# A change to a kernel

A Trainium2 kernel in Tile for eight cores. Each change is traced through the code before it is run; then its result is given, and at the end why.

## The inputs

From the reference program:

~~~python
D_MODEL = 1024
BATCH = 1
SEQ = 256
DEPTH = 2
D_CONV_A = 512
CONV_A_WIDTH = 3
D_CONV_B = 512
CONV_B_WIDTH = 31
N_HEADS = 16
HEAD_DIM = 64
D_ATTN = N_HEADS * HEAD_DIM
BLOCK_Q = 128
N_GROUPS = 4
EXPERTS_PER_GROUP = 8
N_EXPERTS = N_GROUPS * EXPERTS_PER_GROUP
TOP_K = 2
D_EXPERT = 512
ROW_CHUNK = 256
LN_EPS = 1e-5
DEEPNORM_ALPHA = (2 * DEPTH) ** 0.25
DEEPNORM_BETA = (8 * DEPTH) ** -0.25
N_EVEN = (DEPTH + 1) // 2
N_ODD = DEPTH // 2
D_IN_EVEN = 3 * D_CONV_A + 2 * D_CONV_B
D_MIX_EVEN = D_CONV_A + D_CONV_B
kernel_name = "hybrid_conv_stickbreak_hmoe_deepnorm"
~~~

The reference program's inputs, by name, type and shape, before any split over the cores:

~~~text
x: bfloat16 [1, 256, 1024]
even_w_in: bfloat16 [1, 1024, 2560]
even_conv_a: bfloat16 [1, 3, 512]
even_conv_b_w: bfloat16 [1, 31, 512]
even_conv_b_bias: bfloat16 [1, 512]
even_norm_b_g: bfloat16 [1, 512]
even_norm_b_b: bfloat16 [1, 512]
even_w_out: bfloat16 [1, 1024, 1024]
odd_w_qkv: bfloat16 [1, 1024, 3072]
odd_w_o: bfloat16 [1, 1024, 1024]
ln_mix_g: bfloat16 [2, 1024]
ln_mix_b: bfloat16 [2, 1024]
ln_ffn_g: bfloat16 [2, 1024]
ln_ffn_b: bfloat16 [2, 1024]
router_group_w: bfloat16 [2, 1024, 4]
router_group_b: bfloat16 [2, 4]
router_expert_w: bfloat16 [2, 1024, 32]
router_expert_b: bfloat16 [2, 32]
expert_w_up: bfloat16 [2, 32, 1024, 1024]
expert_w_down: bfloat16 [2, 32, 512, 1024]
~~~

## The kernel

This version passes the check below.

~~~python
import concourse.bass as bass
from concourse import mybir
AX = ("core_a", "core_b", "hbm")
BF = mybir.dt.bfloat16
F32 = mybir.dt.float32
U32 = mybir.dt.uint32
ALU = mybir.AluOpType
ACTF = mybir.ActivationFunctionType
ALPHA = 4.0 ** 0.25
EPS = 1e-5
C = 48
HOLD = {"rs1": 51, "ag1": 57, "w1": 81}
def input_shard_spec():
    return {
        "even_conv_a": (None, None, AX),
        "even_conv_b_w": (None, None, AX),
        "even_conv_b_bias": (None, AX),
        "even_norm_b_g": (None, AX),
        "even_norm_b_b": (None, AX),
        "odd_w_o": (None, AX, None),
        "expert_w_up": (None, AX, None, None),
        "expert_w_down": (None, AX, None, None),
    }
def kernel(tc, ins, outs):
    nc = tc.nc
    SYNC = mybir.DependencyInfo(mybir.DependencyClass.Sync, mybir.DependencyReason.DATA)
    G = [list(range(8))]
    V, S, P, T = nc.vector, nc.scalar, nc.gpsimd, nc.tensor
    import contextlib
    es = contextlib.ExitStack()
    with es:
        es.enter_context(tc.manual_schedule(engines={mybir.EngineType.Activation, mybir.EngineType.PE, mybir.EngineType.DVE, mybir.EngineType.SP}))
        cpool = es.enter_context(tc.sbuf_pool(name="cpool", bufs=1))
        wpool = es.enter_context(tc.sbuf_pool(name="wpool", bufs=12))
        xpool = es.enter_context(tc.sbuf_pool(name="xpool", bufs=2))
        psA = es.enter_context(tc.psum_pool(name="psA", bufs=4))
        psU = es.enter_context(tc.psum_pool(name="psU", bufs=2))
        psD = es.enter_context(tc.psum_pool(name="psD", bufs=2))
        def table(name):
            d = S.preload_act_table_set(name)
            tc.keep_in_program_order(d)
        def ct(shape, dt, name):
            return cpool.tile(shape, dt, name=name)
        def tmp(shape, dt, name):
            return xpool.tile(shape, dt, name=name, tag="t1k", bufs=6)
        def bank(kind, dt=F32):
            n = 512 if dt == F32 else 1024
            if kind == "A":
                return psA.tile([128, n], dt, name="bankA")
            if kind == "U":
                return psU.tile([128, n], dt, name="bankU")
            return psD.tile([128, n], dt, name="bankD")
        def warm(n, kind="D"):
            ps = bank(kind)
            for _ in range(n):
                T.matmul(ps[:], zer[:, 0:128], zer[:], start=True, stop=True)
        zer = ct([128, 512], BF, "zer")
        V.memset(zer[:], 0.0)
        identf = ct([128, 128], F32, "identf")
        P.memset(identf[:], 0.0)
        P.affine_select(out=identf[:], in_=identf[:], compare_op=ALU.not_equal, fill=1.0, base=0,
                        pattern=[[-1, 128]], channel_multiplier=1)
        identb = ct([128, 128], BF, "identb")
        V.tensor_copy(identb[:], identf[:])
        ones = ct([128, 128], BF, "ones")
        V.memset(ones[:], 1.0)
        umask = ct([128, 128], BF, "umask")
        P.affine_select(out=umask[:], in_=ones[:], compare_op=ALU.is_gt, fill=0.0, base=0,
                        pattern=[[1, 128]], channel_multiplier=-1)
        x = ins["x"][0]
        xb = ct([128, 2, 1024], BF, "xb")
        prm = ct([37, 64], BF, "prm")
        nc.sync.dma_start(out=xb[:, 0, :], in_=x[0:128, :])
        nc.sync.dma_start(out=xb[:, 1, :], in_=x[128:256, :])
        nc.scalar.dma_start(out=prm[0:31, :], in_=ins["even_conv_b_w"][0])
        nc.scalar.dma_start(out=prm[31:34, :], in_=ins["even_conv_a"][0])
        nc.scalar.dma_start(out=prm[34:35, :], in_=ins["even_conv_b_bias"][:])
        nc.scalar.dma_start(out=prm[35:36, :], in_=ins["even_norm_b_g"][:])
        nc.scalar.dma_start(out=prm[36:37, :], in_=ins["even_norm_b_b"][:])
        table("silu_and_others")
        chunks = []
        def paced(out, in_, dist=4):
            d = nc.sync.dma_start(out=out, in_=in_)
            if len(chunks) >= dist:
                tc.add_manual_dep(d.ins, chunks[-dist].ins.name, SYNC, reason="pace")
            chunks.append(d)
        def hold(k, d):
            if k in HOLD:
                tc.add_manual_dep(chunks[HOLD[k]].ins, d.ins.name, SYNC, reason="hold")
        wup = {}
        wdn = {}
        def load_expert(l, e):
            src = ins["expert_w_up"][l, e].rearrange("(k p) n -> p k n", p=128)
            for hf in range(2):
                if (l, e, hf) == (0, 0, 0):
                    t = wfirst
                else:
                    t = wpool.tile([128, 4, 1024], BF, name="wch")
                for kk in range(4):
                    if (l, e, hf, kk) == (0, 0, 0, 0):
                        continue
                    paced(t[:, kk, :], src[:, 4 * hf + kk, :])
                wup[l, e, hf] = t
        def load_down(l, e):
            t = wpool.tile([128, 4, 1024], BF, name="wch")
            for kk in range(4):
                paced(t[:, kk, :], ins["expert_w_down"][l, e, 128 * kk:128 * kk + 128, :])
            wdn[l, e] = t
        def load_layer(l):
            for q in range(2):
                load_expert(l, 2 * q)
                load_expert(l, 2 * q + 1)
                load_down(l, 2 * q)
                load_down(l, 2 * q + 1)
        wfirst = wpool.tile([128, 4, 1024], BF, name="wch")
        paced(wfirst[:, 0, :], ins["expert_w_up"][0, 0, 0:128, :])
        pid = nc.sync.partition_id()
        pidv = nc.vector.partition_id()
        win = cpool.tile([128, 8, 7, 64], BF, name="win", tag="winq")
        win_src = ins["even_w_in"][0].rearrange("(k p) (s c) -> p k s c", p=128, c=512)
        for s, slot in ((4, 2), (3, 0), (1, 4), (2, 6), (0, 5)):
            nc.sync.dma_start(out=win[:, :, slot, :], in_=win_src[:, :, s, bass.ds(pid * 64, 64)])
        lnp = ct([4, 8, 256], BF, "lnp")
        for n, nm in enumerate(["ln_mix_g", "ln_mix_b", "ln_ffn_g", "ln_ffn_b"]):
            P.dma_start(out=lnp[:, 2 * n:2 * n + 2, :], in_=ins[nm].rearrange("l (j c) -> j l c", j=4))
        rgb = ct([8, 2, 128, 4], BF, "rgb")
        P.dma_start(out=rgb[:].rearrange("k l p n -> k l (p n)"), in_=ins["router_group_w"].rearrange("l (k p) n -> k l (p n)", p=128))
        reb = [wpool.tile([8, 128, 32], BF, name="wch") for l in range(2)]
        for l in range(2):
            P.dma_start(out=reb[l][:].rearrange("k p n -> k (p n)"), in_=ins["router_expert_w"][l].rearrange("(k p) n -> k (p n)", p=128))
        rbb = ct([1, 2, 36], BF, "rbb")
        P.dma_start(out=rbb[:, :, 0:4], in_=ins["router_group_b"][:, :].unsqueeze(0))
        P.dma_start(out=rbb[:, :, 4:36], in_=ins["router_expert_b"][:, :].unsqueeze(0))
        wout = ct([128, 1024], BF, "wout")
        wout_src = ins["even_w_out"][0].rearrange("(s r) n -> s r n", s=2)
        nc.sync.dma_start(out=wout[0:64, :], in_=wout_src[1, bass.ds(pid * 64, 64), :])
        nc.sync.dma_start(out=wout[64:128, :], in_=wout_src[0, bass.ds(pid * 64, 64), :])
        load_layer(0)
        wqkv = cpool.tile([128, 8, 3, 128], BF, name="wqkv", tag="winq")
        wqkv_src = ins["odd_w_qkv"][0].rearrange("(k p) (s c) -> p k s c", p=128, c=1024)
        for s in range(3):
            paced(wqkv[:, :, s, :], wqkv_src[:, :, s, bass.ds(pid * 128, 128)])
        wo = ct([128, 1024], BF, "wo")
        paced(wo[:], ins["odd_w_o"][0])
        load_layer(1)
        linc = ct([128, 128], BF, "linc")
        V.tensor_scalar(out=linc[:], in0=umask[:], scalar1=-1.0, scalar2=1.0, op0=ALU.mult, op1=ALU.add)
        mbig = ct([128, 128], BF, "mbig")
        V.tensor_scalar(out=mbig[:], in0=linc[:], scalar1=30000.0, scalar2=None, op0=ALU.mult)
        mneg = ct([128, 128], BF, "mneg")
        V.tensor_scalar(out=mneg[:], in0=linc[:], scalar1=-30000.0, scalar2=None, op0=ALU.mult)
        m16 = ct([128, 16], F32, "m16")
        V.tensor_reduce(out=m16[:], in_=identf[:].rearrange("p (r u) -> p u r", u=16), axis=mybir.AxisListType.X, op=ALU.add)
        sel = ct([128, 2, 32], BF, "sel")
        V.memset(sel[:], 0.0)
        for i in range(2):
            V.tensor_copy(sel[:, i, 16 * i:16 * i + 16], m16[:])
        m32 = ct([128, 32], F32, "m32")
        V.tensor_reduce(out=m32[:], in_=identf[:].rearrange("p (j t) -> p t j", t=32), axis=mybir.AxisListType.X, op=ALU.add)
        blk = ct([128, 1, 4, 32], F32, "blk")
        for n, sg in enumerate([1.0]):
            V.tensor_scalar(out=blk[:, n, :, :], in0=m32[:].unsqueeze(1).to_broadcast([128, 4, 32]),
                            scalar1=sg / 1024.0, scalar2=None, op0=ALU.mult)
        ej = ct([4, 4, 32], BF, "ej")
        V.tensor_copy(ej[:], identf[0:4, 0:4].unsqueeze(2).to_broadcast([4, 4, 32]))
        iotaC = ct([128, C], F32, "iotaC")
        P.iota(iotaC[:], pattern=[[1, C]], base=-1000, channel_multiplier=0, allow_small_or_imprecise_dtypes=True)
        iota32 = ct([32, 32], F32, "iota32")
        P.iota(iota32[:], pattern=[[1, 32]], base=0, channel_multiplier=0, allow_small_or_imprecise_dtypes=True)
        onef = ct([1, 32], F32, "onef")
        V.memset(onef[:], 1.0)
        mhalf = ct([128, 2], F32, "mhalf")
        V.memset(mhalf[:], -0.5)
        r_st = ct([128, 8, 4], F32, "r_st")
        r_rs = [[ct([128, 2, 512], BF, "r_rs%d%d" % (n, hf)) for hf in range(2)] for n in range(2)] * 2
        r_ag = [ct([128, 8, 256], BF, "r_ag%d" % n) for n in range(2)] * 2
        r_w = [ct([128, 2, 4], F32, "r_w%d" % n) for n in range(2)]
        allr = [r_st[:]] + [t[:] for t in r_rs[0] + r_rs[1] + r_ag[:2] + r_w]
        with tc.collective(replica_groups=G, shared_outs=allr, sems=16) as cc:
            nsem = [0]
            def xchg(dst, src, **kw):
                k = nsem[0]
                nsem[0] += 1
                inc = cc.remote_dma_broadcast_einops(dst, src, remote_sem=cc.sems[k], **kw)
                cc.wait_inc(cc.sems[k], inc, acquire=[dst])
            def rs(n, send, hf):
                xchg(r_rs[n][hf][:].rearrange("p i d -> p (i d)"), send[:].rearrange("p i d -> p (i d)"),
                     rearrange="R (S u) f -> S (R u) f", sizes={"u": 16})
            def ag(n, src):
                xchg(r_ag[n][:], src[:], repeat="R (q u) c -> S (R u) q c", sizes={"q": 8, "u": 16})
            def agt(xn):
                ps = bank("U", BF)
                for h in range(2):
                    T.transpose(ps[:, 128 * h:128 * h + 128], xn[:, 128 * h:128 * h + 128], identb[:])
                xnT = ct([128, 256], BF, "xnT")
                hold("ag1", V.tensor_copy(xnT[:], ps[:, 0:256]))
                xchg(r_ag[1][:], xnT[:], repeat="R p f -> S p R f")
            def sum_partials(n):
                ps = bank("U")
                for j in range(4):
                    for i in range(2):
                        T.matmul(ps[32 * j:32 * j + 32, 0:256], sel[:, i, :], r_rs[n][j // 2][:, i, 256 * (j % 2):256 * (j % 2) + 256],
                                 start=(i == 0), stop=(i == 1), tile_position=(0, 32 * j))
                return ps
            def deepnorm(ps, resid, gi, tag, last=False, l=None, w1=2):
                z = tmp([128, 256], F32, "z" + tag)
                st = ct([128, 2], F32, "st" + tag)
                V.scalar_tensor_tensor(out=z[:], in0=resid[:], scalar=ALPHA, in1=ps[:, 0:256], op0=ALU.mult, op1=ALU.add,
                                       accum_out=st[:, 0:1])
                junk = tmp([128, 256], F32, "jk" + tag)
                S.activation(out=junk[:], in_=z[:], func=ACTF.Square, accum_out=st[:, 1:2])
                if l is not None:
                    tp = bank("U")
                    for h in range(2):
                        T.transpose(tp[:, 128 * h:128 * h + 128], z[:, 128 * h:128 * h + 128], identf[:])
                    zt = tmp([128, 2, 128], F32, "zt" + tag)
                    S.copy(zt[:].rearrange("p h t -> p (h t)"), tp[:, 0:256])
                if l is None:
                    warm(w1)
                pst = bank("U")
                T.matmul(pst[:, 0:2], blk[:, 0].rearrange("p j t -> p (j t)"), st[:], start=True, stop=True)
                ms = ct([128, 2], F32, "ms" + tag)
                V.tensor_copy(ms[:], pst[:, 0:2])
                var = ct([128, 1], F32, "var" + tag)
                V.scalar_tensor_tensor(out=var[:], in0=ms[:, 0:1], scalar=ms[:, 0:1], in1=ms[:, 1:2], op0=ALU.mult, op1=ALU.subtract)
                lv = ct([128, 1], F32, "lv" + tag)
                S.activation(out=lv[:], in_=var[:], func=ACTF.Ln, bias=EPS, scale=-1.0)
                rstd = ct([128, 1], F32, "rstd" + tag)
                S.activation(out=rstd[:], in_=lv[:], func=ACTF.Exp, scale=-0.5)
                t1 = tmp([128, 256], F32, "t1" + tag)
                V.scalar_tensor_tensor(out=t1[:], in0=z[:], scalar=ms[:, 0:1], in1=lnv[:, gi], op0=ALU.subtract, op1=ALU.mult)
                xn = ct([128, 256], BF, "xn" + tag)
                V.scalar_tensor_tensor(out=xn[:], in0=t1[:], scalar=rstd[:], in1=lnv[:, gi + 2], op0=ALU.mult, op1=ALU.add)
                if l is not None:
                    lp = bank("U")
                    for h in range(2):
                        for j in range(4):
                            T.matmul(lp[0:32, 0:36], zt[:, h, 32 * j:32 * j + 32], rws[:, 2 * j + h, l, :],
                                     start=(h == 0 and j == 0), stop=(h == 1 and j == 3))
                    router(l, lp, ms, rstd, xn)
                xf = None
                if not last:
                    xf = ct([128, 256], F32, "xf" + tag)
                    V.scalar_tensor_tensor(out=xf[:], in0=t1[:], scalar=rstd[:], in1=lnv[:, gi + 2], op0=ALU.mult, op1=ALU.add)
                return xn, xf
            def router(l, lp, ms, rstd, xn):
                tg = "r%d" % l
                ag(2 * l, xn)
                lt = ct([32, 36], F32, "lt" + tg)
                V.scalar_tensor_tensor(out=lt[:], in0=sW[:, l, :], scalar=ms[0:32, 0:1], in1=lp[0:32, 0:36], op0=ALU.mult, op1=ALU.add)
                lg = ct([32, 36], F32, "lg" + tg)
                V.scalar_tensor_tensor(out=lg[:], in0=lt[:], scalar=rstd[0:32], in1=cW[:, l, :], op0=ALU.mult, op1=ALU.add)
                gm = ct([32, 1], F32, "gm" + tg)
                V.tensor_reduce(out=gm[:], in_=lg[:, 0:4], axis=mybir.AxisListType.X, op=ALU.max)
                pen = ct([32, 4], F32, "pen" + tg)
                V.tensor_scalar(out=pen[:], in0=lg[:, 0:4], scalar1=gm[:], scalar2=-1e30, op0=ALU.is_lt, op1=ALU.mult)
                em = ct([32, 4, 8], F32, "em" + tg)
                V.tensor_tensor(out=em[:], in0=lg[:, 4:36].rearrange("p (g e) -> p g e", g=4),
                                in1=pen[:].unsqueeze(2).to_broadcast([32, 4, 8]), op=ALU.add)
                gs = ct([32, 4], F32, "gs" + tg)
                V.tensor_scalar(out=gs[:], in0=lg[:, 0:4], scalar1=gm[:], scalar2=None, op0=ALU.subtract)
                ge = ct([32, 4], F32, "ge" + tg)
                gsum = ct([32, 1], F32, "gsum" + tg)
                S.activation(out=ge[:], in_=gs[:], func=ACTF.Exp, accum_out=gsum[:])
                emf = em[:].rearrange("p g e -> p (g e)")
                e8 = ct([32, 8], F32, "e8" + tg)
                V.max(out=e8[:], in_=emf)
                es_ = ct([32, 32], F32, "es" + tg)
                V.tensor_scalar(out=es_[:], in0=emf, scalar1=e8[:, 0:1], scalar2=None, op0=ALU.subtract)
                pe = ct([32, 32], F32, "pe" + tg)
                S.activation(out=pe[:], in_=es_[:], func=ACTF.Exp)
                table("silu_and_others")
                ws = ct([32, 32], F32, "ws" + tg)
                s2 = ct([32, 1], F32, "s2" + tg)
                V.scalar_tensor_tensor(out=ws[:], in0=emf, scalar=e8[:, 1:2], in1=pe[:], op0=ALU.is_ge, op1=ALU.mult, accum_out=s2[:])
                den = ct([32, 1], F32, "den" + tg)
                V.tensor_tensor(out=den[:], in0=s2[:], in1=gsum[:], op=ALU.mult)
                rec = ct([32, 1], F32, "rec" + tg)
                V.reciprocal(out=rec[:], in_=den[:])
                wg = ct([32, 32], F32, "wg" + tg)
                hold("w%d" % l, V.tensor_scalar(out=wg[:], in0=ws[:], scalar1=rec[:], scalar2=None, op0=ALU.mult))
                xchg(r_w[l][:], wg[:], rearrange="R (i u) (S e) -> S (R u) i e", sizes={"u": 16, "e": 4, "i": 2, "S": 8})
                if l == 0:
                    prep0(1)
                    prep2(2)
                    prep2(3)
                    prep3(1, P)
                    prep4(1)
                else:
                    warm(8)
            def evac(dst, src, k):
                if k % 2 == 0:
                    return V.tensor_copy(dst, src)
                return S.copy(dst, src)
            def moe(l, xa):
                tg = "m%d" % l
                wl = r_w[l]
                wlf = wl[:].rearrange("p i e -> p (i e)")
                mask = ct([128, 8], BF, "mask" + tg)
                V.tensor_scalar(out=mask[:], in0=wlf, scalar1=0.0, scalar2=None, op0=ALU.is_gt)
                pp = bank("U")
                T.matmul(pp[:, 0:8], umask[:], mask[:], start=True, stop=True, skip_group_check=True)
                T.matmul(pp[:, 4:8], ones[:], mask[:, 0:4], start=False, stop=True, skip_group_check=True)
                posm = ct([128, 8], F32, "posm" + tg)
                V.scalar_tensor_tensor(out=posm[:], in0=mask[:], scalar=-1000.0, in1=pp[:, 0:8], op0=ALU.mult, op1=ALU.add)
                sm = xpool.tile([128, 8, C], BF, name="sm", bufs=1)
                sw = xpool.tile([128, 8, C], BF, name="sw", bufs=1)
                smv = sm[:].rearrange("p (i q b) c -> p q i b c", i=2, q=2)
                posv = posm[:].rearrange("p (i q b) -> p q i b", i=2, q=2)
                for q in range(2):
                    for i in range(2):
                        V.tensor_tensor(out=smv[:, q, i], in0=iotaC[:].unsqueeze(1).to_broadcast([128, 2, C]),
                                        in1=posv[:, q, i].unsqueeze(2).to_broadcast([128, 2, C]), op=ALU.is_equal)
                P.tensor_tensor(out=sw[:], in0=sm[:], in1=wlf.unsqueeze(2).to_broadcast([128, 8, C]), op=ALU.mult)
                xg = []
                for q in range(2):
                    t = xpool.tile([128, 8, 2 * C], BF, name="xg")
                    for hf in range(2):
                        ps = bank("A")
                        for kk in range(4):
                            k = 4 * hf + kk
                            j, h = k // 2, k % 2
                            for i in range(2):
                                T.matmul(ps[:, 2 * C * kk:2 * C * kk + 2 * C], xa[:, 2 * j + i, 128 * h:128 * h + 128],
                                         sm[:, 4 * i + 2 * q:4 * i + 2 * q + 2, :].rearrange("p e c -> p (e c)"),
                                         start=(i == 0), stop=(i == 1))
                        evac(t[:, 4 * hf:4 * hf + 4, :].rearrange("p k c -> p (k c)"), ps[:, 0:8 * C], hf)
                    xg.append(t)
                swt = []
                def selt(q):
                    ps = bank("U", BF)
                    for i in range(2):
                        T.transpose(ps[0:2 * C, 128 * i:128 * i + 128],
                                    sw[:, 4 * i + 2 * q:4 * i + 2 * q + 2, :].rearrange("p e c -> p (e c)"), identb[:])
                    t = xpool.tile([2 * C, 2, 128], BF, name="swt")
                    V.tensor_copy(t[:].rearrange("p i t -> p (i t)"), ps[0:2 * C, 0:256])
                    swt.append(t)
                hs = {}
                ups = {}
                def up(e, hf):
                    q, b = e // 2, e % 2
                    if hf == 0:
                        ups[e] = bank("U")
                    ps = ups[e]
                    w = wup[l, e, hf]
                    for m in range(8):
                        for kk in range(4):
                            T.matmul(ps[:, C * m:C * m + C], w[:, kk, 128 * m:128 * m + 128],
                                     xg[q][:, 4 * hf + kk, C * b:C * b + C], start=(hf == 0 and m == 0 and kk == 0),
                                     stop=(hf == 1 and kk == 3), skip_group_check=True)
                    if hf == 1:
                        sg = xpool.tile([128, 4 * C], F32, name="sg")
                        S.activation(out=sg[:], in_=ps[:, 0:4 * C], func=ACTF.Silu)
                        h = xpool.tile([128, 4, C], BF, name="h", bufs=3)
                        V.tensor_tensor(out=h[:].rearrange("p f c -> p (f c)"), in0=sg[:], in1=ps[:, 4 * C:8 * C], op=ALU.mult)
                        hs[e] = h
                dn = {}
                def down(e):
                    q, b = e // 2, e % 2
                    if b == 0:
                        dn[q] = [bank("D"), bank("D")]
                    w = wdn[l, e]
                    for fk in range(4):
                        for dk in range(8):
                            ps = dn[q][dk // 4]
                            o = 2 * C * (dk % 4) + C * b
                            T.matmul(ps[:, o:o + C], w[:, fk, 128 * dk:128 * dk + 128], hs[e][:, fk, :],
                                     start=(b == 0 and fk == 0 and dk % 4 == 0), stop=(fk == 3), skip_group_check=True)
                        if e == 3 and fk < 3:
                            warm(1, "U")
                def ytev(q):
                    t = xpool.tile([128, 8, 2 * C], BF, name="yt")
                    for hf in range(2):
                        evac(t[:, 4 * hf:4 * hf + 4, :].rearrange("p k c -> p (k c)"), dn[q][hf][:, 0:8 * C], hf)
                    return t
                def ytr(t, kind):
                    y = xpool.tile([2 * C, 2, 512], BF, name="y")
                    for n in range(2):
                        ps = bank(kind, BF)
                        for dk in range(4):
                            T.transpose(ps[0:2 * C, 128 * dk:128 * dk + 128], t[:, 4 * n + dk, :], identb[:])
                        evac(y[:, n, :], ps[0:2 * C, 0:512], n)
                    return y
                acc = []
                def comb(q, y, n):
                    for i in range(2):
                        T.matmul(acc[i][n][:], swt[q][:, i, :], y[:, n, :], start=(q == 0), stop=(q == 1))
                up(0, 0)
                up(0, 1)
                selt(0)
                selt(1)
                up(1, 0)
                up(1, 1)
                down(0)
                up(2, 0)
                up(2, 1)
                down(1)
                yt0 = ytev(0)
                up(3, 0)
                y0 = ytr(yt0, "D")
                up(3, 1)
                acc += [[bank("A") for n in range(2)] for i in range(2)]
                down(2)
                down(3)
                yt1 = ytev(1)
                comb(0, y0, 0)
                y1 = ytr(yt1, "U")
                comb(0, y0, 1)
                for n in range(2):
                    comb(1, y1, n)
                    send = xpool.tile([128, 2, 512], BF, name="send")
                    for i in range(2):
                        d = evac(send[:, i, :], acc[i][n][:], i)
                    rs(2 * l + 1, send, n)
                if l == 0:
                    hold("rs1", d)
            warm(7)
            xT = ct([128, 8, 256], BF, "xT")
            for g in range(4):
                ps = bank("A", BF)
                for kk in range(2):
                    k = 2 * g + kk
                    for a in range(2):
                        T.transpose(ps[:, 256 * kk + 128 * a:256 * kk + 128 * a + 128], xb[:, a, 128 * k:128 * k + 128], identb[:])
                evac(xT[:, 2 * g:2 * g + 2, :].rearrange("p k t -> p (k t)"), ps[:, 0:512], g)
                if g % 2 == 0:
                    V.tensor_copy(win[:, :, 3 - g, :], win[:, :, 2 - g, :])
            prm_ps = bank("A")
            prmd = ct([37, 2, 64], BF, "prmd")
            V.tensor_copy(prmd[:], prm[:].unsqueeze(1).to_broadcast([37, 2, 64]))
            T.matmul(prm_ps[:, 0:37], prmd[:].rearrange("p s c -> p (s c)"), identb[0:37, 0:37], start=True, stop=True)
            prmT = ct([128, 38], F32, "prmT")
            V.memset(prmT[:], 0.0)
            V.tensor_copy(prmT[:, 0:37], prm_ps[:, 0:37])
            halfw = ct([128, 31], F32, "halfw")
            V.tensor_scalar(out=halfw[:], in0=prmT[:, 0:31], scalar1=0.5, scalar2=None, op0=ALU.mult)
            dg = ct([128, 16, 64], BF, "dg")
            V.memset(dg[64:128, 15, :], 0.0)
            V.tensor_tensor(out=dg[0:64], in0=identb[0:64, 0:64].unsqueeze(1).to_broadcast([64, 16, 64]),
                            in1=halfw[0:64, 0:31:2].unsqueeze(2).to_broadcast([64, 16, 64]), op=ALU.mult)
            V.tensor_tensor(out=dg[64:128, 0:15], in0=identb[64:128, 64:128].unsqueeze(1).to_broadcast([64, 15, 64]),
                            in1=halfw[64:128, 1:31:2].unsqueeze(2).to_broadcast([64, 15, 64]), op=ALU.mult)
            dga = ct([64, 3, 64], BF, "dga")
            V.tensor_tensor(out=dga[:], in0=identb[0:64, 0:64].unsqueeze(1).to_broadcast([64, 3, 64]),
                            in1=prmT[0:64, 31:34].unsqueeze(2).to_broadcast([64, 3, 64]), op=ALU.mult)
            selb = ct([37, 128], BF, "selb")
            V.tensor_copy(selb[:], identb[0:37, 34:35].to_broadcast([37, 128]))
            pv = bank("A")
            pa = bank("A")
            for s, col in ((2, 256), (0, 0)):
                for k in range(8):
                    T.matmul(pv[:, col:col + 256], win[:, k, s:s + 2, :].rearrange("p s c -> p (s c)"), xT[:, k, :],
                             start=(k == 0), stop=(k == 7))
            for k in range(8):
                T.matmul(pa[0:64, 256:512], win[:, k, 6, :], xT[:, k, :], start=(k == 0), stop=(k == 7))
            for k in range(8):
                T.matmul(pa[:, 0:256], win[:, k, 4:6, :].rearrange("p s c -> p (s c)"), xT[:, k, :], start=(k == 0), stop=(k == 7))
            g2 = ct([128, 288], BF, "g2")
            V.memset(g2[:], 0.0)
            th = tmp([128, 256], F32, "th")
            S.activation(out=th[:], in_=pv[:, 256:512], func=ACTF.Tanh, scale=0.5)
            V.scalar_tensor_tensor(out=g2[0:64, 30:286], in0=th[0:64], scalar=1.0, in1=pv[0:64, 0:256], op0=ALU.add, op1=ALU.mult)
            V.scalar_tensor_tensor(out=g2[64:128, 29:285], in0=th[64:128], scalar=1.0, in1=pv[64:128, 0:256], op0=ALU.add, op1=ALU.mult)
            p2 = ct([64, 258], BF, "p2")
            V.memset(p2[:, 0:2], 0.0)
            av = tmp([64, 256], F32, "av")
            S.copy(av[:], pa[0:64, 256:512])
            V.tensor_tensor(out=p2[:, 2:258], in0=av[:], in1=pa[0:64, 0:256], op=ALU.mult)
            ab = ct([128, 256], F32, "ab")
            S.copy(ab[64:128], pa[64:128, 0:256])
            pc = bank("A")
            for i in range(2):
                for kk in range(16):
                    T.matmul(pc[:, 64 * i:64 * i + 64], g2[:, 2 * kk + 128 * i:2 * kk + 128 * i + 128], dg[:, kk, :],
                             start=(kk == 0), stop=False)
                T.matmul(pc[:, 64 * i:64 * i + 64], selb[:], prm[:], start=False, stop=True)
            st0 = ct([128, 4], F32, "st0")
            V.tensor_reduce(out=st0[:, 0:2], in_=pc[:, 0:128].rearrange("p (i c) -> p i c", i=2), axis=mybir.AxisListType.X, op=ALU.add)
            sqj = tmp([128, 256], F32, "sqj")
            for i in range(2):
                S.activation(out=sqj[:, 64 * i:64 * i + 64], in_=pc[:, 64 * i:64 * i + 64], func=ACTF.Square, accum_out=st0[:, 2 + i:3 + i])
            gbt = ct([128, 2, 64], F32, "gbt")
            V.tensor_copy(gbt[:].rearrange("p i c -> p (i c)"), pc[:, 0:128])
            xchg(r_st[:], st0[:], repeat="R p c -> S p R c")
            pca = bank("A")
            for kk in range(3):
                T.matmul(pca[64:128, 0:256], dga[:, kk, :], p2[:, kk:kk + 256], start=(kk == 0), stop=(kk == 2),
                         tile_position=(0, 64))
            yT = ct([128, 256], BF, "yT")
            V.tensor_tensor(out=yT[64:128], in0=ab[64:128], in1=pca[64:128, 0:256], op=ALU.mult)
            lnv = ct([128, 8, 256], BF, "lnv")
            xres = ct([128, 256], F32, "xres0")
            own = ct([128, 2, 32], BF, "own")
            V.memset(own[:], 0.0)
            for i in range(2):
                V.tensor_copy(own[:, i, 16 * i:16 * i + 16], identb[:, bass.ds(pidv * 16, 16)])
            rwf = ct([128, 2, 8, 36], F32, "rwf")
            rbf = ct([1, 2, 36], F32, "rbf")
            P.tensor_copy(rbf[:], rbb[:])
            onesf = ct([128, 32], F32, "onesf")
            P.memset(onesf[:], 1.0)
            gcol = ct([128, 4, 4, 2], F32, "gcol")
            rws = ct([128, 8, 2, 36], F32, "rws")
            bbc = ct([128, 2, 8, 32], F32, "bbc")
            sW = ct([32, 2, 36], F32, "sW")
            cW = ct([32, 2, 36], F32, "cW")
            def prep0(l):
                ps = bank("D")
                for n in range(36):
                    src = rgb[:, l, :, n] if n < 4 else reb[l][:, :, n - 4]
                    T.matmul(ps[:, 8 * n:8 * n + 8], src, identb[0:8, 0:8], start=True, stop=True)
                S.copy(rwf[:, l], ps[:, 0:288].rearrange("p (n k) -> p k n", k=8))
            def prep1():
                ps = bank("D")
                for v in range(4):
                    for h in range(2):
                        T.matmul(ps[:, 8 * v + 4 * h:8 * v + 4 * h + 4], lnp[:, v, 128 * h:128 * h + 128], identb[0:4, 0:4],
                                 start=True, stop=True)
                S.copy(gcol[:].rearrange("p v j h -> p v h j"), ps[:, 0:32].rearrange("p (v h j) -> p v h j", v=4, h=2))
                ps = bank("D")
                for i in range(2):
                    for j in range(4):
                        T.matmul(ps[32 * j:32 * j + 32, 0:256], own[:, i, :], xb[:, i, 256 * j:256 * j + 256],
                                 start=(i == 0), stop=(i == 1), tile_position=(0, 32 * j))
                S.copy(xres[:], ps[:, 0:256])
            def prep2(n):
                ps = bank("D")
                T.matmul(ps[:], ej[:].rearrange("p j t -> p (j t)"),
                         lnp[:, 2 * n:2 * n + 2, :].rearrange("p a c -> p (a c)"), start=True, stop=True)
                S.copy(lnv[:, 2 * n:2 * n + 2, :].rearrange("p a c -> p (a c)"), ps[:])
            def prep3(l, eng):
                eng.tensor_tensor(out=rws[:, :, l, :], in0=rwf[:, l], in1=gcol[:, l].rearrange("p j h -> p (j h)").unsqueeze(2).to_broadcast([128, 8, 36]), op=ALU.mult)
                eng.tensor_copy(bbc[:, l], gcol[:, 2 + l].rearrange("p j h -> p (j h)").unsqueeze(2).to_broadcast([128, 8, 32]))
            def prep4(l):
                ps = bank("D")
                for k in range(8):
                    T.matmul(ps[0:32, 0:36], onesf[:], rws[:, k, l, :], start=(k == 0), stop=(k == 7))
                T.matmul(ps[0:32, 36:72], onef[:], rbf[:, l, :], start=True, stop=False)
                for k in range(8):
                    T.matmul(ps[0:32, 36:72], bbc[:, l, k, :], rwf[:, l, k, :], start=False, stop=(k == 7))
                S.activation(out=sW[:, l, :], in_=ps[0:32, 0:36], func=ACTF.Copy, scale=-1.0)
                S.copy(cW[:, l, :], ps[0:32, 36:72])
            prep0(0)
            prep1()
            prep2(0)
            prep2(1)
            tot = ct([128, 4], F32, "tot0")
            V.tensor_reduce(out=tot[:], in_=r_st[:].rearrange("p r c -> p c r"), axis=mybir.AxisListType.X, op=ALU.add)
            mb = ct([128, 4], F32, "mb")
            V.tensor_scalar(out=mb[:], in0=tot[:], scalar1=1.0 / 512.0, scalar2=None, op0=ALU.mult)
            msq = ct([128, 2], F32, "msq")
            V.tensor_tensor(out=msq[:], in0=mb[:, 0:2], in1=mb[:, 0:2], op=ALU.mult)
            vb = ct([128, 2], F32, "vb")
            V.scalar_tensor_tensor(out=vb[:], in0=mb[:, 2:4], scalar=EPS, in1=msq[:], op0=ALU.add, op1=ALU.subtract)
            rsb = ct([128, 2], F32, "rsb")
            P.tensor_tensor(out=rsb[:], in0=vb[:], in1=mhalf[:], op=ALU.pow)
            nb = ct([128, 2, 64], BF, "nb")
            for i in range(2):
                V.tensor_scalar(out=nb[:, i, :], in0=gbt[:, i, :], scalar1=mb[:, i:i + 1], scalar2=rsb[:, i:i + 1],
                                op0=ALU.subtract, op1=ALU.mult)
            pnb = bank("A", BF)
            for i in range(2):
                T.transpose(pnb[0:64, 128 * i:128 * i + 128], nb[:, i, :], identb[:])
            S.activation(out=yT[0:64], in_=pnb[0:64, 0:256], func=ACTF.Silu, scale=prmT[0:64, 35:36], bias=prmT[0:64, 36:37])
            def project(k, oT, w):
                for n in range(2):
                    send = xpool.tile([128, 2, 512], BF, name="send")
                    for i in range(2):
                        ps = bank("A")
                        T.matmul(ps[:], oT[:, 128 * i:128 * i + 128], w[:, 512 * n:512 * n + 512], start=True, stop=True)
                        d = evac(send[:, i, :], ps[:], i)
                    rs(k, send, n)
                hold("rs%d" % k, d)
            prep3(0, V)
            project(0, yT, wout)
            table("natural_log_exp_and_others")
            prep4(0)
            xn, xf = deepnorm(sum_partials(0), xres, 0, "a", l=0)
            moe(0, r_ag[0])
            warm(8)
            table("natural_log_exp_and_others")
            xn, xf2 = deepnorm(sum_partials(1), xf, 4, "b")
            agt(xn)
            warm(10)
            xT2 = r_ag[1][:].rearrange("p r (h j i u) -> p h j i r u", h=2, j=4, i=2)
            pq = bank("A")
            for k in range(8):
                T.matmul(pq[:, 0:256], wqkv[:, k, 0, :], xT2[:, k % 2, k // 2], start=(k == 0), stop=(k == 7))
            pk = bank("A")
            for k in range(8):
                T.matmul(pk[:, 0:256], wqkv[:, k, 1, :], xT2[:, k % 2, k // 2], start=(k == 0), stop=(k == 7))
            qT = ct([128, 256], BF, "qT")
            S.activation(out=qT[:], in_=pq[:, 0:256], func=ACTF.Copy, scale=0.125)
            kT = ct([128, 256], BF, "kT")
            V.tensor_copy(kT[:], pk[:, 0:256])
            kN = ct([128, 256], BF, "kN")
            V.tensor_scalar(out=kN[:], in0=kT[:], scalar1=-1.0, scalar2=None, op0=ALU.mult)
            po = bank("U")
            zs, sps, prs = [], [], []
            for h in range(2):
                r = slice(64 * h, 64 * h + 64)
                pz = bank("A")
                T.matmul(pz[:, 0:256], kT[r, 0:128], qT[r, :], start=True, stop=True, skip_group_check=True)
                T.matmul(pz[:, 256:384], kT[r, 128:256], qT[r, 128:256], start=False, stop=True, skip_group_check=True)
                T.matmul(pz[:, 0:128], identb[:], mneg[:], start=False, stop=True, skip_group_check=True)
                T.matmul(pz[:, 256:384], identb[:], mneg[:], start=False, stop=True, skip_group_check=True)
                zs.append(pz)
            pvv = bank("D")
            for k in range(8):
                T.matmul(pvv[:, 0:256], wqkv[:, k, 2, :], xT2[:, k % 2, k // 2], start=(k == 0), stop=(k == 7))
            vT = ct([128, 256], BF, "vT")
            V.tensor_copy(vT[:], pvv[:, 0:256])
            vt = ct([128, 2, 128], BF, "vt")
            for h in range(2):
                r = slice(64 * h, 64 * h + 64)
                pr = bank("A")
                T.matmul(pr[:, 0:256], kN[r, 0:128], qT[r, :], start=True, stop=True, skip_group_check=True)
                T.matmul(pr[:, 256:384], kN[r, 128:256], qT[r, 128:256], start=False, stop=True, skip_group_check=True)
                T.matmul(pr[:, 0:128], identb[:], mbig[:], start=False, stop=True, skip_group_check=True)
                T.matmul(pr[:, 256:384], identb[:], mbig[:], start=False, stop=True, skip_group_check=True)
                prs.append(pr)
            warm(3)
            pvt = bank("U", BF)
            for a in range(2):
                T.transpose(pvt[:, 128 * a:128 * a + 128], vT[:, 128 * a:128 * a + 128], identb[:])
            azs, sps, ats = [], [], []
            for h in range(2):
                az = xpool.tile([128, 384], F32, name="az")
                S.activation(out=az[:], in_=zs[h][:, 0:384], func=ACTF.Abs)
                azs.append(az)
            for h in range(2):
                S.activation(out=azs[h][:], in_=azs[h][:], func=ACTF.Exp, scale=-1.0)
            for h in range(2):
                S.activation(out=azs[h][:], in_=azs[h][:], func=ACTF.Ln, bias=1.0)
                sp = xpool.tile([128, 384], BF, name="sp")
                V.scalar_tensor_tensor(out=sp[:], in0=zs[h][:, 0:384], scalar=0.0, in1=azs[h][:], op0=ALU.max, op1=ALU.add)
                sps.append(sp)
            V.tensor_copy(vt[:].rearrange("p a d -> p (a d)"), pvt[:, 0:256])
            for h in range(2):
                sp = sps[h]
                pr = prs[h]
                T.matmul(pr[:, 0:256], linc[:], sp[:, 0:256], start=False, stop=True, skip_group_check=True)
                T.matmul(pr[:, 128:256], ones[:], sp[:, 256:384], start=False, stop=True, skip_group_check=True)
                T.matmul(pr[:, 256:384], linc[:], sp[:, 256:384], start=False, stop=True, skip_group_check=True)
                at = xpool.tile([128, 384], BF, name="at")
                S.activation(out=at[:], in_=pr[:, 0:384], func=ACTF.Exp, scale=-1.0)
                ats.append(at)
                warm(1)
            for h in range(2):
                r = slice(64 * h, 64 * h + 64)
                at = ats[h]
                T.matmul(po[r, 0:256], vt[:, 0, r], at[:, 0:256], start=True, stop=True, tile_position=(0, 64 * h), skip_group_check=True)
                T.matmul(po[r, 128:256], vt[:, 1, r], at[:, 256:384], start=False, stop=True, tile_position=(0, 64 * h), skip_group_check=True)
            oT = ct([128, 256], BF, "oT")
            V.tensor_copy(oT[:], po[:, 0:256])
            project(2, oT, wo)
            warm(8)
            xn, xf3 = deepnorm(sum_partials(2), xf2, 1, "c", l=1)
            moe(1, r_ag[2])
            warm(5)
            table("natural_log_exp_and_others")
            xn, _ = deepnorm(sum_partials(3), xf3, 5, "d", last=True)
            fin = r_ag[3][:].rearrange("p (j i) c -> p j i c", i=2)
            ov = outs[0][0].rearrange("(i p) (j c) -> p j i c", i=2, j=4)
            for hf in range(2):
                xchg(r_ag[3][:, 4 * hf:4 * hf + 4, :], xn[64 * hf:64 * hf + 64, :], repeat="R (q u) c -> S (R u) q c", sizes={"q": 4, "u": 16})
                for i in range(2):
                    (nc.sync if i == 0 else nc.scalar).dma_start(out=ov[:, 2 * hf:2 * hf + 2, i], in_=fin[:, 2 * hf:2 * hf + 2, i])
~~~

## The check

Each version is built for the chip and then run in the instruction-level simulator with its race detector on. The run must end, and the outputs must be finite and agree with the reference within bounds. A version can fail by a data race, a semaphore race, a deadlock, NaN or inf, wrong values, a read of memory that it has not written, or a refusal by the build. The simulator fills memory that was never written with NaN and refuses most reads of bytes that still belong to an earlier tile. Tile gives a tile its slot at its first write; tiles of one tag take their slots in the order in which the code first writes them, while other ready work may be reordered; a deadlock over slots is found when the kernel is built.

## Change 1, to the kernel above

~~~diff
--- before.py
+++ after.py
@@ -142,7 +142,6 @@
             paced(wqkv[:, :, s, :], wqkv_src[:, :, s, bass.ds(pid * 128, 128)])
         wo = ct([128, 1024], BF, "wo")
         paced(wo[:], ins["odd_w_o"][0])
-        load_layer(1)
         linc = ct([128, 128], BF, "linc")
         V.tensor_scalar(out=linc[:], in0=umask[:], scalar1=-1.0, scalar2=1.0, op0=ALU.mult, op1=ALU.add)
         mbig = ct([128, 128], BF, "mbig")
@@ -385,12 +384,20 @@
                 def comb(q, y, n):
                     for i in range(2):
                         T.matmul(acc[i][n][:], swt[q][:, i, :], y[:, n, :], start=(q == 0), stop=(q == 1))
+                cnti = ct([1, 1], mybir.dt.int32, "cnti" + tg)
+                V.memset(cnti[:], 0)
+                rv = nc.values_load(cnti[0:1, 0:1], engines=[mybir.EngineType.PE, mybir.EngineType.Activation, mybir.EngineType.DVE, mybir.EngineType.Pool, mybir.EngineType.SP], min_val=0, max_val=4096)
                 up(0, 0)
                 up(0, 1)
                 selt(0)
                 selt(1)
                 up(1, 0)
                 up(1, 1)
+                dum = ct([128, 16], F32, "dum" + tg)
+                with tc.If(rv > 0):
+                    V.tensor_copy(dum[:], identf[:, 0:16])
+                if l == 0:
+                    load_layer(1)
                 down(0)
                 up(2, 0)
                 up(2, 1)
~~~

### Trace

1. The diff, hunk by hunk.
   - Hunk 1 removes `load_layer(1)` after `paced(wo[:], ...)`. It touches `chunks`, the SP queue and tag "wch".
   - Hunk 2a adds `cnti` ([1,1] int32), a DVE memset, and `nc.values_load` on PE, Activation, DVE, Pool and SP.
   - Hunk 2b adds `dum` ([128,16] F32) and `tc.If(rv > 0)` around one DVE copy, after `up(1, 1)`.
   - Hunk 2c calls `load_layer(1)` in `moe(0)`, between the If and `down(0)`.

2. Chunk numbering. The `wfirst` piece is chunk 0. `load_layer(0)` gives 4·8−1 pieces of up weights and 4·4 of down weights, 47 in all, so chunks 1 to 47. The `wqkv` loop gives 48, 49 and 50, and `wo` is 51. `load_layer(1)` gives 52 to 99, before and after the change. `HOLD` = 51, 57, 81 therefore names the same transfers.

3. Do the holds still find their list entries? `hold("rs1", d)` runs at the end of `moe(0)` and needs index 51. `hold("ag1", ...)` runs in `agt` and needs 57. `hold("w1", ...)` runs in `router(1)` and needs 81. All 100 entries exist by `down(0)` of `moe(0)`, so no index error. The keys "w0", "rs0" and "rs2" are not in `HOLD`.

4. Are layer-1 weights loaded under the right names before use? `wup[1, e, hf]` and `wdn[1, e]` are filled in `moe(0)` and read in `moe(1)`. Tag "wch" keeps its first-write order: `wfirst`, the two `reb` tiles, eleven more of layer 0, then twelve of layer 1. Layer-1 tiles wait for releases of layer-0 tiles, as their 12 slots require. In `paced`, chunk 52 still depends on 48. Closed.

5. New operands. `cnti` is written by the memset before `values_load` reads it, and `dum` has no reader. Both are small. `identf` is complete long before. With the counter 0 the branch is not taken and no output depends on `dum`. Values are not altered.

6. Which way does a hold point? In `paced`, `tc.add_manual_dep(d.ins, chunks[-dist].ins.name, SYNC, ...)` makes the later transfer wait for the earlier. By the same argument order, `tc.add_manual_dep(chunks[HOLD[k]].ins, d.ins.name, ...)` makes chunk 51 wait for `d`. For "rs1", `d` is the last `evac(send[:, i, :], acc[i][n][:], i)` with i = 1, which is `S.copy` on Activation, at the very end of `moe(0)`.

7. What stands behind chunk 51 on SP? `manual_schedule` lists SP, Activation, PE and DVE, so their program order is kept. In the passing code the next SP items are the chunks from 52 on, which only feed `moe(1)`; nothing before `d` needs them. In the new code SP's next item is its `values_load`, then the If, then chunk 52. Both stand behind a transfer that is blocked until `d`.

8. What stands before `d` on Activation? Its own `values_load` and the same If come earlier in `moe(0)`; then come the evacuations of `down` and `comb`, and last `d`. Thus `d` is after the If.

9. Is the If one item or five separate branches? Tile schedules an If as a discrete unit that nothing outside interleaves with, and `rv` was loaded on all five engines, SP included. As a unit the chain closes: If, after SP's chunk 51; chunk 51, after `d` by manual dependency; `d`, after the If on Activation. Nothing at run time breaks it, for the edge from chunk 51 to `d` is unconditional, and the counter's value plays no part.

10. Could separate per-engine branches escape? Then SP would idle at chunk 51 while Activation, PE and DVE pass their own branch and reach `d`; SP would follow later. The printed lines do not show how the join is made. Yet chunk 51 would still be in the stretch before the If and wait on an instruction in the stretch after it, a forward edge across the block boundary. The Trainium skill does not say how such a block joins.

11. Other places. The pace edges run forward in order. `xchg` semaphores are untouched, with one entry of `cc.sems` per call in the same order. PSUM banks are unchanged. No race or value fault appears.

12. Weighing. Steps 6 to 9 give a cycle through chunk 51, `d` and the If, met in the first `moe` on any schedule if the If is a unit across the engines. The forecast is a deadlock, most likely found as the kernel is built; the escape in step 10 is the remaining chance of a pass.

Verdict before the run: it deadlocks (chance of passing: 15 in 100).

### Result

The version deadlocked.

~~~text
concourse.bass_interp.DeadlockException: Deadlock detected!
Core 0, ins I-229, InstDMACopy from kernel.py::83 deadlocked waiting for instruction I-1310, InstTensorCopy from kernel.py::293 to complete in instruction I-229
Core 0, ins I-763, InstTensorLoad from kernel.py::389 deadlocked waiting for instruction I-229, InstDMACopy from kernel.py::83 to start in instruction I-763
Core 0, ins I-766, InstRegisterAlu from kernel.py::389 deadlocked waiting for instruction I-763, InstTensorLoad from kernel.py::389 to start in instruction I-766
Core 0, ins I-768, InstRegisterAlu from kernel.py::389 deadlocked waiting for instruction I-766, InstRegisterAlu from kernel.py::389 to start in instruction I-768
Core 0, ins I-921, BassTileConditionalBlock from kernel.py::397 deadlocked waiting for instruction
~~~

## Trying a fix

Steps 6 to 9 found this cycle. I-229 at line 83 is chunk 51; I-1310 at line 293 is evac's `S.copy`, the held `d`; I-763 is SP's load for `rv`, behind I-229. The hold must name chunk 52, the first transfer behind the If; indices 57 and 81 already lie there.

~~~diff
--- before.py
+++ after.py
@@ -10,5 +10,5 @@
 EPS = 1e-5
 C = 48
-HOLD = {"rs1": 51, "ag1": 57, "w1": 81}
+HOLD = {"rs1": 52, "ag1": 57, "w1": 81}
 def input_shard_spec():
     return {
~~~

SP reaches the first If after chunk 51, which now waits only for earlier work; chunk 52 and `d` both follow that If. Chunks 57 and 81 wait for instructions before the second If, and the twelve layer-1 tiles take slots released by then. `wo` has its own storage, so its earlier load overwrites nothing. The remaining risk is a fault in the loaded value or in a join that the deadlock hid. Chance of passing: 85 in 100.

The patched version passed the check.

The run confirms that the build no longer stops on this cycle and that no second fault stood behind it; the patched version was not run on a chip. The patch cures the fault. It gives up the hold on `wo`, whose transfer now waits for its slot in the pace alone. "The hold must name chunk 52" is too strong: a later chunk of layer 1 also stands behind the first If. No other place needs mending.

## Why change 1 failed

The deciding rule comes from code and message together: a transfer that an engine must get past to reach a branch shared with other engines must not be held on an instruction that comes after that branch. The change moved `load_layer(1)`, and with it two of the three held transfers, behind the If, but left the third in front. The kernel before the change has the same hold but no `values_load` or If on SP, so SP could wait there without stopping anything that `moe(0)` needed.

On a chip. The build stops while the instructions are being ordered, so no program exists and nothing reaches a chip.

The trace in hindsight. The forecast was right, and steps 6 to 9 decided it. The recount of the chunks agrees with step 2.

The result settles the direction of `add_manual_dep`, which step 6 read from `paced`. It also settles the doubt of step 10, "Could separate per-engine branches escape?": the message orders a single `BassTileConditionalBlock`, and the load for `rv` is already stuck before it. Step 10 rested on a guess about the join. The trace named no second fault, and the patched version showed none.

To carry over. When a runtime branch on all engines is put into a manually scheduled kernel, list every transfer or other instruction queued before it on each engine and check that none is held, by a manual dependency, on an instruction after the branch. Moving some of the held transfers behind it does not help while one stays in front.
